# A change to a kernel

A Trainium2 kernel in Tile. Each change is traced through the code before it is run; then its result is given, and at the end why.

## The inputs

From the reference program:

~~~python
D_MODEL = 1024
BATCH = 1
SEQ = 512
DEPTH = 1
D_RNN = 1344
RNN_BLOCKS = 16
RNN_BLOCK_W = D_RNN // RNN_BLOCKS
RNN_CONV_W = 4
LRU_C = 8.0
N_HEADS = 16
N_KV = 4
HEAD_DIM = 64
GROUP = N_HEADS // N_KV
CMP_LEN = 32
CMP_STRIDE = 16
CMP_HIDDEN = 128
SEL_LEN = 64
N_SELECT = 16
WINDOW = 512
Q_BLOCK = 64
D_FF = 3 * D_MODEL
FFN_CONV_W = 3
EPS = 1e-6
NEG = -1e30
FORCE = 1e6
kernel_name = 'hybrid_rglru_nsa_convffn'
_drawn_inputs = setup_inputs
def setup_inputs(seed: int = 0) -> dict:
    key = jax.random.key(seed)
    k = jax.random.split(key, 28)
    def nrm(kk, shape, scale):
        return jax.random.normal(kk, shape, jnp.float32) * scale
    d, hd = D_MODEL, HEAD_DIM
    n_in = 2 * D_RNN + N_HEADS * hd + 6 * N_KV * hd + 3 * N_HEADS + 2 * d
    u = jax.random.uniform(k[9], (D_RNN,), jnp.float32, 0.9, 0.999)
    sg = u ** (1.0 / LRU_C)
    lam = jnp.log(sg) - jnp.log1p(-sg)
    return {
        'x': nrm(k[0], (BATCH, SEQ, d), 1.0),
        'norm1_g': 1.0 + nrm(k[1], (d,), 0.02),
        'w_in': nrm(k[2], (d, n_in), d ** -0.5),
        'rnn_conv_w': nrm(k[3], (RNN_CONV_W, D_RNN), RNN_CONV_W ** -0.5),
        'rnn_conv_b': nrm(k[4], (D_RNN,), 0.02),
        'rg_w_a': nrm(k[5], (RNN_BLOCKS, RNN_BLOCK_W, RNN_BLOCK_W), RNN_BLOCK_W ** -0.5),
        'rg_b_a': nrm(k[6], (D_RNN,), 0.02),
        'rg_w_x': nrm(k[7], (RNN_BLOCKS, RNN_BLOCK_W, RNN_BLOCK_W), RNN_BLOCK_W ** -0.5),
        'rg_b_x': nrm(k[8], (D_RNN,), 0.02),
        'lru_lambda': lam,
        'w_rnn_out': nrm(k[10], (D_RNN, d), D_RNN ** -0.5),
        'q_norm_g': 1.0 + nrm(k[11], (hd,), 0.02),
        'k_cmp_norm_g': 1.0 + nrm(k[12], (hd,), 0.02),
        'k_slc_norm_g': 1.0 + nrm(k[13], (hd,), 0.02),
        'k_win_norm_g': 1.0 + nrm(k[14], (hd,), 0.02),
        'cmp_pe_k': nrm(k[15], (CMP_LEN, hd), 0.1),
        'cmp_w1_k': nrm(k[16], (CMP_LEN * hd, CMP_HIDDEN), (CMP_LEN * hd) ** -0.5),
        'cmp_w2_k': nrm(k[17], (CMP_HIDDEN, hd), CMP_HIDDEN ** -0.5),
        'cmp_pe_v': nrm(k[18], (CMP_LEN, hd), 0.1),
        'cmp_w1_v': nrm(k[19], (CMP_LEN * hd, CMP_HIDDEN), (CMP_LEN * hd) ** -0.5),
        'cmp_w2_v': nrm(k[20], (CMP_HIDDEN, hd), CMP_HIDDEN ** -0.5),
        'w_attn_out': nrm(k[21], (N_HEADS * hd, d), (N_HEADS * hd) ** -0.5),
        'w_out': nrm(k[22], (d, d), d ** -0.5),
        'norm2_g': 1.0 + nrm(k[23], (d,), 0.02),
        'w_up': nrm(k[24], (d, 2 * D_FF), d ** -0.5),
        'ffn_conv_w': nrm(k[25], (FFN_CONV_W, 2 * D_FF), FFN_CONV_W ** -0.5),
        'ffn_conv_b': nrm(k[26], (2 * D_FF,), 0.02),
        'w_down': nrm(k[27], (D_FF, d), D_FF ** -0.5),
    }
def setup_inputs(seed=0):
    import zlib
    import numpy as np
    out = dict(_drawn_inputs(seed))
    spreads = {}
    factors = {'norm1_g': 6.662,
     'rg_b_a': 24.75,
     'rg_b_x': 8.0,
     'q_norm_g': 8.0,
     'k_cmp_norm_g': 50.155,
     'k_slc_norm_g': 8.0,
     'k_win_norm_g': 8.0,
     'cmp_pe_k': 8.0,
     'cmp_pe_v': 27.536,
     'norm2_g': 15.532,
     'ffn_conv_b': 15.375,
     'rnn_conv_b': 3.635}
    for name, (base, spread) in spreads.items():
        noise = np.random.default_rng([zlib.crc32(name.encode()), seed]).standard_normal(out[name].shape)
        drawn = base * np.exp(spread * noise) if base else spread * noise
        out[name] = jnp.asarray(drawn.astype(out[name].dtype))
    for name, factor in factors.items():
        out[name] = (out[name] * factor).astype(out[name].dtype)
    return out
~~~

## The kernel

This version passes the check below. Parts that the changes do not touch are left out, as marked.

~~~python
from contextlib import ExitStack
import numpy as np
import concourse.bass as bass
import concourse.tile as tile
from concourse import mybir
F32 = mybir.dt.float32
F32R = mybir.dt.float32r
I32 = mybir.dt.int32
AF = mybir.ActivationFunctionType
ALU = mybir.AluOpType
AX = mybir.AxisListType
PSUM = bass.MemoryType.PSUM
S = 512
D = 1024
D_RNN = 1344
D_FF = 3072
CH = 126
NCH = 11
NEG = -8e30
EPS = 1e-6
KO = D // 128
FC = D_FF // 128
P_G1, P_G2, P_KS, P_KW, P_KC, P_QG = 0, 8, 16, 17, 18, 19
P_CW, P_CB, P_BA, P_BX, P_LAM = 20, 64, 75, 86, 97
P_FW, P_FB = 108, 252
NP_ = 300
C_ID, C_ONE, C_MASK, C_CM, C_C01, C_BO, C_RM = 0, 128, 256, 768, 896, 1024, 1026
NC_ = 1030
MGR_IN = 8
FILLS = [("q", 2), ("q", 3), ("qn", 1), ("mga", 0), ("mga", 1), ("k", 1), ("kf", 2), ("q", 4), ("q", 5), ("qn", 2),
         ("v", 1), ("mga", 2), ("q", 6), ("mga", 3), ("kf", 3), ("q", 7), ("qn", 3)]
FILLS += [("mga", c) for c in range(4, 8)] + [("mgr", c) for c in range(MGR_IN)]
# ... lines 33 to 39 stand in the diff
RT_L = 10
RES = 0
# ... lines 42 to 64 stand in the diff
    p += [("w1v", 0, 1024), ("w1v", 1, 1024), ("q", 1, 1024), ("w2", 0, 192)]
    p += [("v0", 0, 912), ("v0", 1, 912), ("v0", 2, 608)]
    for k, c in FILLS:
        if k == "k":
            p += [("ks", c, 1024), ("kw", c, 1024)]
        elif k == "v":
            p += [("v1", 0, 1024), ("v1", 1, 1024)]
        elif k in ("q", "mga", "mgr"):
            p.append((k, c, 1024))
    p += [("ao", c, 1024) for c in range(8)]
    p += [(k, c, 256 if (k, c) == ("rg", 5) else 1024) for k, c in RNN_STEPS if k not in ("scan", "gelu")]
    for m in range(8):
        p += [("mgr", m, 1024)] * (m >= MGR_IN) + [("ro", 2 * m, 768), ("ro", 2 * m + 1, 640)]
    p += [("wo", c, 1024) for c in range(8)]
    for j in range(FC):
        p += [("up", j, 1024), ("up", FC + j, 1024)]
    p += [("dn", c, 1024) for c in range(24)]
    return p
PLAN = weight_plan()
WIDX = {(n, c): i for i, (n, c, _) in enumerate(PLAN)}
def drain(g):
    while True:
        try:
            next(g)
        except StopIteration as e:
            return e.value
class Kern:
    def __init__(self, tc, nc, a, out, dbg=None):
# ... lines 93 to 98 stand in the diff
        raw = (rp or self.wp).tile([128, 1024], F32, name="wraw", bufs=1 if rp else 2)
        hi = self.wp.tile([128, 1024], F32R, name="whi", bufs=3)
        lo = self.wp.tile([128, 1024], F32R, name="wlo", bufs=3)
        return raw, hi, lo
    def _wprep(self, i, rp=None, pri=WPRI):
        nc = self.nc
        name, c, n = PLAN[i]
        raw, hi, lo = self.wtiles(rp)
        nc.sync.dma_start(raw[:, :n], self.a["w"][i, :, :n])
# ... lines 108 to 113 stand in the diff
        while self.wpos <= min(i + ahead, len(PLAN) - 1):
            self._wprep(self.wpos)
            self.wpos += 1
        return self.wready.pop((name, c))
    def mm3(self, ps, wt, cols, rhs, first, last):
        nc = self.nc
        wh, wl = wt
        xh, xl = rhs
        nc.tensor.matmul(ps, wh[:, cols], xh, start=first, stop=False)
        nc.tensor.matmul(ps, wh[:, cols], xl, start=False, stop=False)
        nc.tensor.matmul(ps, wl[:, cols], xh, start=False, stop=last)
    def proj_g(self, name, c):
        wt = self.w(name, c)
        ps = self.mmps()
        for k in range(KO):
            self.mm3(ps, wt, slice(128 * k, 128 * k + 128), (self.xh[:, k], self.xl[:, k]), k == 0, k == KO - 1)
            yield
        return ps
    def mmps(self):
        if self.early is None:
            return self.ps.tile([128, S], F32, name="mm", bufs=self.mmb)
        tag = EARLY[self.early]
        self.early += 1
        return self.ps.tile([128, S], F32, name="em", tag={"m": "mm", "S": "S"}[tag], bufs={"m": 2, "S": 3}[tag])
    def proj(self, name, c):
        return drain(self.proj_g(name, c))
    def split(self, hi, lo, src):
        self.nc.scalar.copy(hi, src)
        self.nc.vector.tensor_sub(lo, src, hi.bitcast(F32))
    def rsqrt(self, y, m, t):
        v = self.nc.vector
        v.tensor_scalar(y.bitcast(I32), m.bitcast(I32), -0.5, 1597463007.0, op0=ALU.mult, op1=ALU.add)
        v.tensor_mul(t, y, y)
        v.tensor_mul(t, t, m)
        v.scalar_tensor_tensor(t, t, -10.0 / 3, t, ALU.add, ALU.mult)
        v.scalar_tensor_tensor(y, t, 5.0, y, ALU.add, ALU.mult)
# ... lines 150 to 157 left out
    def norm_sq(self, k, x, pool):
# ... lines 159 to 166 left out
        if k == KO - 1:
            self.sqs = [pool.tile([128, S], F32R, name=n) for n in ("sqh", "sql")]
            self.split(*self.sqs, self.sqa)
    def norm_sum(self, msp):
        for n, sq in enumerate(self.sqs):
# ... lines 172 to 178 left out
    def build(self):
        tc, nc, a = self.tc, self.nc, self.a
        tp = lambda name, **kw: tc.tile_pool(name=name, bufs=1, reuse_waits="tile", **kw)
        L = ExitStack()
        with L:
            self.cst = L.enter_context(tp("cst"))
            self.wp = L.enter_context(tp("wp"))
            xp = L.enter_context(tp("xp"))
# ... lines 187 to 190 left out
                    self.mg[n, c] = drp.tile([128, S], F32, name=f"{n}{c}")
            self.pp = self.cst.tile([128, NP_], F32, name="pp")
            self.cc = self.cst.tile([128, NC_], F32, name="cc")
            self.ones = self.cst.tile([128, 128], F32R, name="ones")
            self.rstd = self.cst.tile([128, S], F32, name="rstd")
            self.rstdt = self.cst.tile([128, 4], F32, name="rstdt")
            nc.scalar.dma_start(self.pp, a["pp"])
            self.ident = self.cc[:, C_ID:C_ID + 128]
            self.xh = xp.tile([128, KO, S], F32R, name="xh")
            self.xl = xp.tile([128, KO, S], F32R, name="xl")
            if True:
                R2 = ExitStack()
                with R2:
                    with tp("at") as self.at, ExitStack() as at_ps, tc.manual_schedule(engines={mybir.EngineType.PE}):
                        self.ps = at_ps.enter_context(tp("psA", space=PSUM))
                        self.mmb = 2
                        self.early = 0
                        with tp("ea1", side="right") as self.ea:
                            pss = self.norm1()
                        with tp("ea2", side="right") as self.ea:
                            self.before_heads(pss)
                        self.early = None
                        otp = R2.enter_context(tp("otp", side="right"))
                        self.ot = otp.tile([128, KO, S], F32, name="ot")
                        self.mgo = at_ps.enter_context(tp("mgo"))
                        self.pool_lo = POOL_LO
                        with tp("hd") as self.hd:
                            fills = self.heads()
                        otl = R2.enter_context(tp("otl", side="right"))
                        self.out_split(otl)
                        for _ in fills:
                            self.tick()
                        self.pool_lo = False
                    mgp = L.enter_context(tp("mgp"))
                    self.ma = mgp.tile([128, KO, S], F32, name="ma")
                    PB = ExitStack()
# ... lines 227 to 235 stand in the diff
                        self.mh = self.mr.tile([128, KO, S], F32R, name="mh")
                        self.ml = self.mr.tile([128, KO, S], F32R, name="ml")
                        self.merge()
                        self.xn = mgp.tile([128, KO, S], F32, name="xn", tag="ma")
                        self.w_out()
            with tp("ff") as self.ff:
                self.ffn()
            PB.close()
    def run(self, g):
        while True:
            try:
                next(g)
            except StopIteration as e:
                return e.value
            self.tick()
    def norm1(self):
        nc, a, at = self.nc, self.a, self.ea
        self.queue = []
        x = at.tile([128, KO, S], F32, name="x")
        msp = self.ps.tile([128, S], F32, name="msp", tag="O", bufs=1)
        warm = self.ea.tile([128, S], F32R, name="warm")
        nc.vector.memset(warm.bitcast(F32), 0.0)
        wt = [self.wtiles(), self.wtiles()]
        n = 256
        c = [slice(n * j, n * j + n) for j in range(4)]
        for j in range(4):
            for i in range(2):
                nc.sync.dma_start(wt[i][0][:, c[j]], a["w"][i, :, c[j]])
                nc.sync.dma_start(x[:, 2 * j + i], a["x"][:, 2 * j + i])
        for _ in range(WARM):
            nc.tensor.matmul(msp, warm[:, 0:128], warm, start=True, stop=True)
        nc.vector.memset(self.ones.bitcast(F32), 1.0)
        pss = [self.mmps() for _ in range(2)]
        for j in range(4):
            for i in range(2):
                k = 2 * j + i
                raw, hi, lo = wt[i]
                self.split(hi[:, c[j]], lo[:, c[j]], raw[:, c[j]])
                self.norm_in(k, x[:, k], P_G1)
                if i == 1:
                    for kk in (k - 1, k):
                        for ps, w in zip(pss, wt):
                            self.mm3(ps, w[1:], slice(128 * kk, 128 * kk + 128), (self.xh[:, kk], self.xl[:, kk]),
                                     kk == 0, kk == KO - 1)
                if k == KO - 1:
                    self._wprep(2, self.ea, W2PRI)
                    nc.sync.dma_start(self.cc, a["cc"])
                if k >= SQ_D:
                    self.norm_sq(k - SQ_D, x[:, k - SQ_D], at)
        self.wpos = 2
        self.wpos = 3
        for k in range(KO - SQ_D, KO):
            self.norm_sq(k, x[:, k], at)
        g = self.proj_g("vc", 0)
        for _ in range(NS_L):
            next(g)
        self.norm_sum(msp)
        pss.append(drain(g))
        self.norm_fin(msp, at)
        self.rstd2t = self.cst.tile([128, 4], F32, name="rstd2t")
        def rest():
            pt = self.ps.tile([128, S], F32, name="T", bufs=2)
            for t in range(4):
                nc.tensor.transpose(pt[:, 128 * t:128 * t + 128], self.rstd[:, 128 * t:128 * t + 128], self.ident)
            nc.vector.tensor_copy(self.rstdt, pt.rearrange("p (t c) -> p t c", t=4)[:, :, 0])
            nc.vector.tensor_mul(self.rstd2t, self.rstdt, self.rstdt)
            nc.vector.tensor_scalar(self.rstd2t, self.rstd2t, 1.0 / 64, None, op0=ALU.mult)
        self.later(RT_L, rest)
        return pss
    def before_heads(self, pss):
        nc, at = self.nc, self.at
        self.gkq = self.cst.tile([128, 3], F32, name="gkq")
# ... lines 308 to 321 stand in the diff
        self.run(self.v_pair0())
    def later(self, n, f):
        self.queue.append([n, f])
    def tick(self):
        for e in self.queue:
            e[0] -= 1
        while self.queue and self.queue[0][0] <= 0:
            self.queue.pop(0)[1]()
    def heads(self):
        fills = self.fills()
        due = [0.0, 0]
        def fill(n):
            due[0] += n
            while due[0] >= 1:
                due[0] -= 1
                if due[1] < 128 + 8 * MGR_IN - RES:
                    next(fills, None)
                    due[1] += 1
                self.tick()
        S0 = self.scores(0)
# ... lines 342 to 358 stand in the diff
                            next(nx)
                            fill(1)
                    next(at, None)
                    if step == CMP_AT and h % 4 == 3 and h < 15:
                        self.cmp_scores(h // 4 + 1)
                    for _ in range(ns):
                        next(nx, None)
                    fill(FILL_RATE)
                if h < 15:
                    cur = drain(nx)
                drain(at)
        return fills
    def fills(self):
        nc = self.nc
        for kind, c in FILLS:
            if kind == "q":
                yield from self.q_proj(c)
            elif kind == "qn":
                self.later(QN_L, lambda c=c: self.q_norm(c))
            elif kind == "k":
                yield from self.k_pair(c)
            elif kind == "kf":
                self.later(1, lambda c=c: self.k_fin(c))
            elif kind == "v":
                yield from self.v_pair(c)
            else:
                ps = yield from self.proj_g(kind, c)
                g = self.mgo.tile([128, S], F32, name="mgo", bufs=2)
                nc.vector.tensor_mul(g, ps, self.rstd)
                nc.sync.dma_start(self.mg[kind, c], g)
    def compress_in(self, kind, pss):
        nc, at = self.nc, self.ea
        f = at.tile([128, 4, 8, 35], F32, name="cf", bufs=1)
        nc.sync.dma_start(f[:, :, :, 32:35], self.a["pe" + kind])
        for c in range(2):
# ... lines 394 to 396 left out
            for g in range(2):
                for par in range(2):
                    o = slice(64 * par, 64 * par + 64)
                    i = slice(64 * g, 64 * g + 64)
# ... lines 401 to 406 left out
    def compress_hid(self, kind):
        nc, at = self.nc, self.ea
        ch = getattr(self, "ch" + kind)
        ps = self.mmps()[:, 0:272].rearrange("p (s g i) -> p s g i", s=2, g=4)
        for m in range(16):
            if m % 8 == 0:
                wh, wl = self.w("w1" + kind, m // 8)
            col = slice(128 * (m % 8), 128 * (m % 8) + 128)
# ... lines 415 to 429 left out
        if kind == "k":
            self.hk = at.tile([128, 2, 128], F32R, name="hk")
            self.split(self.hk[:, 0], self.hk[:, 1], hid.rearrange("p g i -> p (g i)"))
# ... lines 433 to 437 left out
    def compress_out(self):
# ... lines 439 to 441 left out
        ps = self.mmps()[:, 0:256].rearrange("p (g d) -> p g d", g=4)
# ... lines 443 to 449 left out
        self.split(self.vc2[:, 0], self.vc2[:, 1], ps)
        yield
        ps = self.mmps()[:, 0:128]
        self.mm3(ps, (w2h, w2l), slice(0, 128), (hk[:, 0], hk[:, 1]), True, True)
# ... lines 454 to 460 left out
        def rest():
# ... lines 462 to 467 left out
            self.split(self.kcs[:, :, 0], self.kcs[:, :, 1], kv)
        self.later(2, rest)
    def head_ms(self, ps, dst):
# ... lines 471 to 479 left out
        self.later(MS_L, rest)
# ... lines 481 to 489 left out
    def k_pair(self, p):
# ... lines 491 to 493 left out
        for x, name in enumerate(("ks", "kw")):
# ... lines 495 to 498 left out
            raws.append(raw)
# ... lines 500 to 515 left out
        self.later(KL1, lambda: scale(0))
        self.later(KL1, lambda: expand(1))
        self.later(KL2, lambda: scale(1))
        self.kraw[p] = raws
    def k_fin(self, g):
# ... lines 521 to 524 left out
        i = slice(64 * (g % 2), 64 * (g % 2) + 64)
        o = slice(64 - i.start, 128 - i.start)
        for x, raw in enumerate(self.kraw[g // 2]):
# ... lines 528 to 531 left out
    def q_proj(self, c):
        nc, at = self.nc, self.at
        ps = yield from self.proj_g("q", c)
# ... lines 535 to 537 left out
        for g in range(2):
            q = at.tile([128, S], F32R, name="qs", bufs=QS_B)
            i = slice(64 * g, 64 * g + 64)
            o = slice(64 - 64 * g, 128 - 64 * g)
# ... lines 542 to 548 left out
    def v_pair0(self):
        nc, at = self.nc, self.at
        n, kk = 304, 3
        pss = [self.ps.tile([128, n], F32, name="v0", tag=t, bufs=b) for t, b in (("S", 3), ("S", 3), ("O", 1), ("S", 3))]
        for k in range(KO):
            if k % kk == 0:
                wh, wl = self.w("v0", k // kk)
            col = slice(n * (k % kk), n * (k % kk) + n)
            for t in range(4):
                tok = slice(128 * t, 128 * t + 128)
# ... lines 559 to 577 left out
    def v_pair(self, p):
        nc, at = self.nc, self.at
        n, kk = 256, 4
        ws = [self.w(f"v{p}", j, ahead=0) for j in range(2)]
        for t in range(4):
            ps = self.ps.tile([128, n], F32, name="mm", bufs=self.mmb)
            for k in range(KO):
                wh, wl = ws[k // kk]
                col = slice(n * (k % kk), n * (k % kk) + n)
                tok = slice(128 * t, 128 * t + 128)
# ... lines 588 to 593 left out
    def cmp_scores(self, g):
        nc, at = self.nc, self.at
        s = self.hd.tile([128, 4, 4, 32], F32, name="cs", bufs=1)
        lo = self.hd.tile([128, 4, 4, 32], F32, name="cl", bufs=1)
        cm = self.cc[:, C_CM:C_CM + 128].rearrange("p (o t i) -> p o t i", o=1, t=4)
        c01 = self.cc[:, C_C01:C_C01 + 128].rearrange("p (t i) -> p t i", t=4)
        for r2 in range(2):
            ps = self.ps.tile([128, 2, 4, 64], F32, name="S", bufs=3)
            for r in range(2):
                q = self.qs[4 * g + 2 * r2 + r]
                for t in range(4):
                    nc.tensor.matmul(ps[:, r, t], q[:, 128 * t:128 * t + 128],
                                     self.kcs[:, g].rearrange("p s i -> p (s i)"), start=True, stop=True)
            hh = slice(2 * r2, 2 * r2 + 2)
            nc.vector.tensor_copy(lo[:, hh], ps[:, :, :, 32:64])
            for r in range(2):
                nc.vector.tensor_tensor(s[:, 2 * r2 + r], ps[:, r, :, 0:32], lo[:, 2 * r2 + r], ALU.add)
        for r in range(4):
            nc.gpsimd.tensor_tensor(s[:, r], s[:, r], cm[:, 0], ALU.add)
        s3 = s.rearrange("p r t i -> p (r t) i")
        l3 = lo.rearrange("p r t i -> p (r t) i")
        m = self.hd.tile([128, 16], F32, name="cmx", bufs=2)
        nc.vector.tensor_reduce(m, s3, axis=AX.X, op=ALU.max)
        b16 = lambda t: t.rearrange("p (a o) -> p a o", o=1).to_broadcast([128, 16, 32])
        rqt = self.hd.tile([128, 4, 4], F32, name="rqt", bufs=2)
        nc.vector.tensor_copy(rqt, self.rq[g].rearrange("p t r -> p r t"))
        nc.gpsimd.tensor_tensor(s3, s3, b16(m), ALU.subtract)
        nc.gpsimd.tensor_tensor(s3, s3, b16(rqt.rearrange("p r t -> p (r t)")), ALU.mult)
        nc.scalar.activation(s3, s3, AF.Exp)
        sm = self.hd.tile([128, 16], F32, name="csm", bufs=2)
        nc.vector.tensor_reduce(sm, s3, axis=AX.X, op=ALU.add)
        nc.vector.reciprocal(sm, sm)
        gv = self.G.rearrange("p t (h x) -> p x h t", x=3)[:, 0, 4 * g:4 * g + 4]
        sm3 = sm.rearrange("p (r t) -> p r t", r=4)
        nc.vector.tensor_tensor(sm3, sm3, gv, ALU.mult)
        for r in range(4):
            nc.gpsimd.tensor_tensor(s[:, r], s[:, r], c01, ALU.mult)
        p = self.hd.tile([128, 4, 4, 32], F32, name="cl", bufs=1)
        nc.gpsimd.tensor_tensor(p.rearrange("p t r i -> p r t i"), s,
                                sm.rearrange("p (r t o) -> p r t o", r=4, o=1).to_broadcast([128, 4, 4, 32]), ALU.mult)
        self.cp = p
    def cmp_probs(self, g):
# ... lines 636 to 642 left out
        with self.tc.high_priority(HPRI):
            self.split(ph, pl, T)
# ... lines 645 to 650 left out
    def scores(self, h):
# ... lines 652 to 661 left out
        for i, xs in ((0, (0, 1)), (1, (0, 1)), (2, (0,)), (3, (0,)), (2, (1,)), (3, (1,))):
# ... lines 663 to 665 left out
            ps = self.ps.tile([128, len(xs), n], F32, name="S", bufs=3)
            nc.tensor.matmul(ps, qt, kh[:, xs[0]:xs[-1] + 1, 0:n], start=True, stop=False)
            nc.tensor.matmul(ps, qt, kl[:, xs[0]:xs[-1] + 1, 0:n], start=False, stop=True)
            for x in xs:
                s[i, x] = self.hd.tile([128, n], F32, name=f"s{i}", bufs=4)
                nc.vector.tensor_tensor_reduce(s[i, x], ps[:, x - xs[0]], mask, 1.0, -3e38, ALU.add, ALU.max,
                                               mx[:, x, i:i + 1])
            if i == 3:
                x = xs[0]
# ... lines 675 to 685 left out
    def attend(self, h, s):
# ... lines 687 to 690 left out
        def pv(lhsT, rhs, q0, last=False):
            for n, r in enumerate(rhs):
# ... lines 693 to 695 left out
        for bank in ([(0, 0)], [(0, 1), (0, 3)], [(1, 0)], [(1, 1), (1, 3)], [(0, 2), (1, 2)]):
# ... lines 697 to 704 left out
            with self.tc.high_priority(HPRI):
                self.split(th, tl, T)
# ... lines 707 to 709 left out
            pend.append([])
            off = 0
            for x, j in bank:
                n = S - 128 * j
                pend[-1].append((self.V[(p, j)][:, 2 * x + g % 2], (th[:, off:off + n], tl[:, off:off + n]), 128 * j))
# ... lines 715 to 723 left out
        o = slice(64 * (h % 2), 64 * (h % 2) + 64)
# ... lines 725 to 727 left out
    def out_split(self, otl):
        self.oh = otl.tile([128, KO, S], F32R, name="oh")
        self.ol = otl.tile([128, KO, S], F32R, name="ol")
        for k in range(KO):
            self.split(self.oh[:, k], self.ol[:, k], self.ot[:, k])
    def attn_out(self):
# ... lines 734 to 737 left out
            self.tab(self.ma[:, k], self.ma[:, k], AF.Sigmoid)
        for m in range(8):
            wt = self.w("ao", m)
            ps = self.ps.tile([128, S], F32, name="mm", bufs=self.mmb)
            for k in range(KO):
                self.mm3(ps, wt, slice(128 * k, 128 * k + 128), (oh[:, k], ol[:, k]), k == 0, k == KO - 1)
            nc.vector.tensor_mul(self.ma[:, m], ps, self.ma[:, m])
    def tab(self, *args, **kw):
        with self.tc.issue_after(self.last_tab.ins):
            self.last_tab = self.nc.scalar.activation(*args, **kw)
    def lru_c8(self):
        nc, rn = self.nc, self.at
        lam = self.pp[:, P_LAM:P_LAM + NCH]
        c8 = self.cst.tile([128, NCH], F32, name="c8")
        t = rn.tile([128, NCH], F32, name="lt")
        y = rn.tile([128, NCH], F32, name="ly")
        s = rn.tile([128, NCH], F32, name="ls")
        v = nc.vector
        v.tensor_scalar(t, lam, -1.0, None, op0=ALU.mult)
        v.tensor_tensor(t, t, lam, ALU.max)
        self.tab(y, t, AF.Exp, scale=-1.0)
        v.tensor_scalar(t, y, 2.0, None, op0=ALU.add)
        v.reciprocal(t, t)
        v.tensor_mul(s, y, t)
        v.tensor_mul(t, s, s)
        v.tensor_scalar(y, t, 2.0 / 19, 2.0 / 17, op0=ALU.mult, op1=ALU.add)
        for n in range(15, 0, -2):
            v.tensor_mul(y, y, t)
            v.tensor_scalar(y, y, 2.0 / n, None, op0=ALU.add)
        v.tensor_mul(y, y, s)
        v.tensor_scalar(t, lam, 0.0, None, op0=ALU.min)
        v.tensor_sub(t, t, y)
        v.tensor_scalar(c8, t, 8.0, None, op0=ALU.mult)
        return c8
    def rnn(self):
# ... lines 773 to 791 stand in the diff
            n = len(xs)
            res = []
            for o in range(n):
                c = 2 * t + o
# ... lines 796 to 807 stand in the diff
                res.append((c, r, iv))
            return res
        def scan(batch):
            av = {}
            for c, r, iv in batch:
# ... lines 813 to 819 stand in the diff
                self.tab(r, r, AF.Sqrt, scale=-1.0)
                nc.vector.tensor_mul(iv, iv, r)
                nc.vector.tensor_tensor_scan(iv, av[c], iv, 0.0, ALU.mult, ALU.add)
                hc[c] = iv
# ... lines 824 to 836 stand in the diff
            if kind == "rx":
                xs[n] = rx(n)
            elif kind == "rg":
                hs[n] = gates(n, [xs[c] for c in range(2 * n, min(2 * n + 2, NCH))])
            elif kind == "scan":
                scan(sum((hs[t] for t in range(2 * n, 2 * n + 2)), []))
            elif kind == "rgate":
                rgate(n)
            else:
                gelu(range(4 * n, min(4 * n + 4, NCH)))
    def merge(self):
        nc, mr = self.nc, self.mr
        for m in range(8):
            sg = mr.tile([128, S], F32, name="sg", bufs=3)
            if m < MGR_IN:
                nc.sync.dma_start(sg, self.mg["mgr", m])
            else:
                pg = self.proj("mgr", m)
                nc.vector.tensor_mul(sg, pg, self.rstd)
            ws = [self.w("ro", 2 * m), self.w("ro", 2 * m + 1)]
            nc.scalar.activation(sg, sg, AF.Sigmoid)
# ... lines 858 to 864 stand in the diff
            self.split(self.mh[:, m], self.ml[:, m], sg)
    def w_out(self):
        nc, mr = self.nc, self.mr
        msp = self.ps.tile([128, S], F32, name="misc")
        for m in range(8):
            wt = self.w("wo", m)
            ps = self.ps.tile([128, S], F32, name="mm", bufs=self.mmb)
            for k in range(KO):
                self.mm3(ps, wt, slice(128 * k, 128 * k + 128), (self.mh[:, k], self.ml[:, k]), k == 0, k == KO - 1)
            xr = mr.tile([128, S], F32, name="xr", bufs=2)
            nc.sync.dma_start(xr, self.a["x"][:, m])
            nc.vector.tensor_add(self.xn[:, m], ps, xr)
        for m in range(8):
            self.norm_in(m, self.xn[:, m], P_G2)
        for m in range(8):
            self.norm_sq(m, self.xn[:, m], mr)
        self.norm_sum(msp)
        self.norm_fin(msp, mr)
    def ffn(self):
        nc, ff = self.nc, self.ff
        fh = ff.tile([128, FC, S], F32R, name="fh")
        fl = ff.tile([128, FC, S], F32R, name="fl")
        pc = lambda base, c: self.pp[:, base + c:base + c + 1]
        nu = 2 * FC
        def up(c):
            ps = self.proj("up", c)
            u = ff.tile([128, S + 2], F32, name="u", bufs=2)
            nc.gpsimd.memset(u[:, 0:2], 0.0)
            nc.vector.tensor_mul(u[:, 2:], ps, self.rstd)
            y = ff.tile([128, S], F32, name="y", bufs=4)
            nc.scalar.activation(y, u[:, 2:], AF.Identity, bias=pc(P_FB, c), scale=pc(P_FW, 2 * nu + c))
            for j in range(2):
                nc.vector.scalar_tensor_tensor(y, u[:, j:j + S], pc(P_FW, j * nu + c), y, ALU.mult, ALU.add)
            return y
        for j in range(FC):
# ... lines 900 to 903 left out
            self.split(fh[:, j], fl[:, j], yg)
        for m in range(8):
            ps = self.ps.tile([128, S], F32, name="mm", bufs=self.mmb)
            for k3 in range(3):
                wt = self.w("dn", 3 * m + k3)
                for k in range(8):
                    kk = 8 * k3 + k
                    self.mm3(ps, wt, slice(128 * k, 128 * k + 128), (fh[:, kk], fl[:, kk]), kk == 0, kk == FC - 1)
# ... lines 912 to 914 left out
def lay_out(i):
    f = np.float32
    w_in = np.asarray(i["w_in"])
    sizes = [D_RNN, D_RNN, 1024] + [256] * 6 + [48, 1024, 1024]
    names = ["rx", "rgate", "q", "kc", "vc", "ks", "vs", "kw", "vw", "ng", "mgr", "mga"]
# ... lines 920 to 925 left out
    chans = [slice(CH * c, min(CH * c + CH, D_RNN)) for c in range(NCH)]
    def pad_cols(w):
        z = np.zeros((w.shape[0], 128), f)
        z[:, :w.shape[1]] = w
        return z
    ro = np.zeros((128, NCH, 1024), f)
    for c, s in enumerate(chans):
        ro[:s.stop - s.start, c] = i["w_rnn_out"][s]
    def gate_block(w, co, ci):
        z = np.zeros((128, 128), f)
        for n in range(16):
            a0, a1 = max(84 * n, chans[ci].start), min(84 * n + 84, chans[ci].stop)
            b0, b1 = max(84 * n, chans[co].start), min(84 * n + 84, chans[co].stop)
            if a0 < a1 and b0 < b1:
                z[a0 - chans[ci].start:a1 - chans[ci].start, b0 - chans[co].start:b1 - chans[co].start] = \
                    w[n, a0 - 84 * n:a1 - 84 * n, b0 - 84 * n:b1 - 84 * n]
        return z
    W = np.zeros((len(PLAN), 128, 1024), f)
    for t, (n, c, cols) in enumerate(PLAN):
        if n in ("rx", "rgate"):
            b = kmaj(pad_cols(wi[n][:, chans[c]]))
        elif n in ("q", "kc", "vc", "ks", "kw", "mgr", "mga"):
            b = kmaj(wi[n][:, 128 * c:128 * c + 128])
        elif n == "v0":
            v = np.concatenate([wi["vs"][:, :128], wi["vw"][:, :128], wi["ng"]], 1)
            b = kmaj(v)[:, 3 * c:3 * c + 3]
        elif n == "v1":
            v = np.concatenate([wi["vs"][:, 128:], wi["vw"][:, 128:]], 1)
            b = kmaj(v)[:, 4 * c:4 * c + 4]
        elif n in ("w1k", "w1v"):
            b = kmaj(np.asarray(i["cmp_w1_" + n[2]]))[:, 8 * c:8 * c + 8]
        elif n == "w2":
            w2k, w2v = np.asarray(i["cmp_w2_k"]), np.asarray(i["cmp_w2_v"])
            b = np.concatenate([w2k, w2k, w2v], 1)
        elif n == "ao":
# ... lines 961 to 967 stand in the diff
        elif n == "wo":
            b = kmaj(np.asarray(i["w_out"])[:, 128 * c:128 * c + 128])
        elif n == "up":
            b = kmaj(np.asarray(i["w_up"])[:, 128 * c:128 * c + 128])
        else:
            m, k3 = divmod(c, 3)
            b = kmaj(np.asarray(i["w_down"])[:, 128 * m:128 * m + 128])[:, 8 * k3:8 * k3 + 8]
        W[t, :, :cols] = b.reshape(128, cols)
    pp = np.zeros((128, NP_), f)
    pp[:, P_G1:P_G1 + 8] = np.asarray(i["norm1_g"]).reshape(8, 128).T
    pp[:, P_G2:P_G2 + 8] = np.asarray(i["norm2_g"]).reshape(8, 128).T
    for col, n in ((P_KS, "k_slc_norm_g"), (P_KW, "k_win_norm_g"), (P_KC, "k_cmp_norm_g"), (P_QG, "q_norm_g")):
        pp[:, col] = np.tile(np.asarray(i[n]), 2)
    for c, s in enumerate(chans):
        n = s.stop - s.start
        for j in range(4):
            pp[:n, P_CW + j * NCH + c] = i["rnn_conv_w"][j, s]
        pp[:n, P_CB + c] = i["rnn_conv_b"][s]
        pp[:n, P_BA + c] = i["rg_b_a"][s]
        pp[:n, P_BX + c] = i["rg_b_x"][s]
        pp[:n, P_LAM + c] = i["lru_lambda"][s]
    nu = 2 * FC
    for j in range(3):
        pp[:, P_FW + j * nu:P_FW + (j + 1) * nu] = np.asarray(i["ffn_conv_w"])[j].reshape(nu, 128).T
    pp[:, P_FB:P_FB + nu] = np.asarray(i["ffn_conv_b"]).reshape(nu, 128).T
    cc = np.zeros((128, NC_), f)
    cc[:, C_ID:C_ID + 128] = np.eye(128)
    cc[:, C_ONE:C_ONE + 128] = 1.0
    ar = np.arange(128)
    cc[:, C_MASK + 384:C_MASK + 512] = np.where(ar[None, :] <= ar[:, None], 0.0, NEG)
    tok = 128 * np.arange(4)[None, :, None] + ar[:, None, None]
    blk = np.arange(32)[None, None, :]
    ok = (16 * blk + 31 <= tok) & (blk < 31)
    cc[:, C_CM:C_CM + 128] = np.where(ok, 0.0, NEG).reshape(128, 128)
    cc[:, C_C01:C_C01 + 128] = ok.reshape(128, 128)
# ... lines 1003 to 1005 left out
    def pe_pad(pe):
        p = np.asarray(pe).reshape(2, 8, 2, 64).transpose(2, 3, 1, 0).reshape(128, 1, 8, 2)
        z = np.zeros((128, 4, 8, 3), f)
        z[..., :2] = p
        return z
    x = np.asarray(i["x"])[0].T.reshape(8, 128, S).transpose(1, 0, 2)
    arrays = {"w": W, "pp": pp, "cc": cc, "pek": pe_pad(i["cmp_pe_k"]), "pev": pe_pad(i["cmp_pe_v"]),
              "x": x}
    return {k: np.ascontiguousarray(v) for k, v in arrays.items()}
def kernel(**inputs):
# ... lines 1016 to 1025 left out
    y = np.asarray(r.results[0]["out_0"])
    return np.ascontiguousarray(y.transpose(1, 0, 2).reshape(D, S).T)[None]
~~~

## The check

Each version is built for the chip and then run in the instruction-level simulator with its race detector on. The run must end, and the outputs must be finite and agree with the reference within bounds. A version can fail by a data race, a semaphore race, a deadlock, NaN or inf, wrong values, a read of memory that it has not written, or a refusal by the build. The simulator fills memory that was never written with NaN and refuses most reads of bytes that still belong to an earlier tile. Tile gives a tile its slot at its first write; tiles of one tag take their slots in the order in which the code first writes them, while other ready work may be reordered; a deadlock over slots is found when the kernel is built. The race detector takes semaphore waits and drains, with what follows from them, as order. Queue order serves between TensorE's matmuls and transposes, except in the row-tile case below; on another engine it does not order a compute instruction's write after an earlier compute instruction's read, whatever the distance. It also counts as data races, when nothing orders them, two engines on one PSUM bank and 32-partition quadrant, reads included; two matmuls from different row tiles of one tiling mode into one bank and quadrant; and two Pool instructions in which different Q7 cores both read or both write the same 16 partitions, the cores being counted from each operand's start partition. A wait on an engine's compute instruction covers its earlier compute instructions. Most reads of SBUF or PSUM bytes last written under another tensor's name are refused, padding included.

## Change 1, to the kernel above

~~~diff
--- before.py
+++ after.py
@@ -33,7 +33,7 @@
 FILL_RATE = 1.85
 LAG = 2
 CSTEP = 4
-PRO = 6
+PRO = 5
 QS_B = 8
 PTH_B = PTL_B = 5
 NS_L = 4
@@ -42,23 +42,26 @@
 SWAP = 0
 WARM = 10
 SQ_D = 2
+ST_B = 4
+R_B = 6
+TM_B = 2
+XC_B = 6
+XH_B = 5
+STQ = "gpsimd"
+EP = 2
 EARLY = "mmSSSmmSSmSm"
 W2PRI = 20
-KL1 = 10
-KL2 = 16
-MS_L = 4
+KL1 = 12
+KL2 = 14
+MS_L = 3
 QN_L = 6
 HPRI = 200
 SCALE = "any"
 WPRI = 0
-CMP_AT = 2
+CMP_AT = 3
 STEPS = (1, 1, 2, 2, 0, 0)
 POOL_LO = True
-RNN_STEPS = [("rx", 0), ("rx", 1), ("rx", 2), ("rg", 0), ("rx", 3), ("rx", 4), ("rg", 1), ("scan", 0),
-             ("rgate", 0), ("rx", 5), ("rgate", 1), ("rgate", 2), ("rgate", 3), ("rx", 6), ("gelu", 0),
-             ("rg", 2), ("rx", 7), ("rx", 8), ("rg", 3), ("scan", 1),
-             ("rx", 9), ("rgate", 4), ("rgate", 5), ("rx", 10), ("rgate", 6), ("rgate", 7), ("gelu", 1),
-             ("rg", 4), ("rg", 5), ("scan", 2), ("rgate", 8), ("rgate", 9), ("rgate", 10), ("gelu", 2)]
+RNN_STEPS = [('rx', 0), ('rx', 1), ('rgate', 0), ('rx', 2), ('rg', 0), ('rx', 3), ('rgate', 1), ('rx', 4), ('rg', 1), ('scan', 0), ('rgate', 2), ('rx', 5), ('rgate', 3), ('rx', 6), ('gelu', 0), ('rg', 2), ('rx', 7), ('rgate', 4), ('rx', 8), ('rg', 3), ('scan', 1), ('rgate', 5), ('rx', 9), ('rgate', 6), ('rx', 10), ('rgate', 7), ('gelu', 1), ('rg', 4), ('rg', 5), ('scan', 2), ('rgate', 8), ('rgate', 9), ('rgate', 10), ('gelu', 2)]
 def weight_plan():
     p = [("kc", 0, 1024), ("kc", 1, 1024), ("vc", 0, 1024), ("vc", 1, 1024)]
     p += [("ks", 0, 1024), ("kw", 0, 1024), ("w1k", 0, 1024), ("w1k", 1, 1024), ("q", 0, 1024)]
@@ -93,6 +96,7 @@
         self.tc, self.nc, self.a, self.out = tc, nc, a, out
         self.dbg = dbg or {}
         self.wpos = 0
+        self.stq = getattr(nc, STQ)
         self.pool_lo = False
         self.wready = {}
     def wtiles(self, rp=None):
@@ -108,6 +112,8 @@
         with self.tc.high_priority(pri):
             nc.scalar.copy(hi[:, :n], raw[:, :n])
             (nc.gpsimd if self.pool_lo else nc.vector).tensor_sub(lo[:, :n], raw[:, :n], hi[:, :n].bitcast(F32))
+        if name == "rg" and n == 1024:
+            self.stq.dma_start(hi[84:126, 512:], lo[84:126, 512:])
         self.wready[(name, c)] = (hi, lo)
     def w(self, name, c, ahead=1):
         i = WIDX[(name, c)]
@@ -227,9 +233,8 @@
                     self.ps = PB.enter_context(tp("psB", space=PSUM))
                     self.mmb = 7
                     self.attn_out()
-                with tp("hgp", side="right") as hgp:
-                    self.hgh = hgp.tile([128, NCH, S], F32R, name="hgh")
-                    self.hgl = hgp.tile([128, NCH, S], F32R, name="hgl")
+                with tp("hgp", side="right") as self.hgp:
+                    self.hgh, self.hgl = {}, {}
                     with tp("rnn") as self.rn:
                         self.rnn()
                     with tp("mrg") as self.mr:
@@ -308,14 +313,18 @@
         nc.vector.tensor_scalar(self.gkq, self.pp[:, P_KS:P_KS + 3], self.pp[:, P_QG:P_QG + 1], None, op0=ALU.mult)
         self.G = at.tile([128, 4, 48], F32, name="G")
         self.kfull, self.kraw, self.qs, self.rq, self.V, self.qms = {}, {}, {}, {}, {}, {}
+        self.pool_lo = EP == 0
         self.run(self.compress_in("k", pss[:2]))
         self.run(self.compress_in("v", pss[2:]))
+        self.pool_lo = EP <= 1
         self.run(self.k_pair(0))
+        self.pool_lo = EP <= 2
         self.run(self.compress_hid("k"))
         self.run(self.q_proj(0))
         self.later(1, lambda: self.k_fin(0))
         self.later(1, lambda: self.k_fin(1))
         self.run(self.compress_hid("v"))
+        self.pool_lo = EP <= 3
         self.run(self.q_proj(1))
         self.later(4, lambda: self.q_norm(0))
         self.run(self.compress_out())
@@ -342,17 +351,17 @@
         for _ in range(6):
             next(S0, None)
             fill(1)
+        self.cmp_scores(0)
         cur = drain(S0)
         fill(PRO)
         self.last_tab = self.last_exp
         self.c8 = self.lru_c8()
-        self.cmp_scores(0)
         if True:
             for h in range(16):
                 nx = self.scores(h + 1) if h < 15 else iter(())
                 at = self.attend(h, cur)
                 for step, ns in enumerate(STEPS):
-                    if step == CSTEP and h % 4 == 0:
+                    if step == (CSTEP if h else CSTEP + 1) and h % 4 == 0:
                         self.cmp_probs(h // 4)
                     if h == 0 and step == 0:
                         for _ in range(SWAP):
@@ -773,19 +782,24 @@
         nc, rn = self.nc, self.rn
         pc = lambda base, c: self.pp[:, base + c:base + c + 1]
         c8 = self.c8
-        hs, hc = {}, {}
+        hs, hc, st = {}, {}, {}
         def rx(c):
             ps = self.proj("rx", c)
             u = rn.tile([128, S + 3], F32, name="u", bufs=2)
             nc.gpsimd.memset(u[:, 0:3], 0.0)
             nc.vector.tensor_mul(u[:, 3:], ps, self.rstd)
-            xc = rn.tile([128, S], F32, name="xc", bufs=5)
+            xc = rn.tile([128, S], F32, name="xc", bufs=XC_B)
             nc.scalar.activation(xc, u[:, 3:], AF.Identity, bias=pc(P_CB, c), scale=pc(P_CW, 3 * NCH + c))
             for j in range(3):
                 nc.vector.scalar_tensor_tensor(xc, u[:, j:j + S], pc(P_CW, j * NCH + c), xc, ALU.mult, ALU.add)
-            xch = rn.tile([128, S], F32R, name="xch", bufs=4)
-            xcl = rn.tile([128, S], F32R, name="xcl", bufs=4)
+            xch = rn.tile([128, S], F32R, name="xch", bufs=XH_B)
+            xcl = rn.tile([128, S], F32R, name="xcl", bufs=XH_B)
             self.split(xch, xcl, xc)
+            if (c ^ 1) < NCH:
+                st[c ^ 1] = rn.tile([128, S], F32R, name="st", bufs=ST_B)
+                i = slice(0, 42) if c % 2 else slice(84, 126)
+                for j, x in ((0, xch), (2, xch), (1, xcl)):
+                    self.stq.dma_start(st[c ^ 1][42 * j:42 * j + 42], x[i])
             return xc, xch, xcl
         def gates(t, xs):
             wt = self.w("rg", t)
@@ -796,12 +810,13 @@
                 pss = []
                 for gi in range(2):
                     ps = self.ps.tile([128, S], F32, name="mm", bufs=self.mmb)
-                    for i in range(n):
-                        b = (gi * n + o) * n + i
-                        self.mm3(ps, wt, slice(128 * b, 128 * b + 128), xs[i][1:], i == 0, i == n - 1)
+                    b = gi * n + o
+                    self.mm3(ps, wt, slice(128 * b, 128 * b + 128), xs[o][1:], True, n == 1)
+                    if n == 2:
+                        nc.tensor.matmul(ps, wt[0][0:126, 512 + 128 * b:640 + 128 * b], st[c][0:126], start=False, stop=True)
                     pss.append(ps)
-                r = rn.tile([128, S], F32, name="r", bufs=6)
-                iv = rn.tile([128, S], F32, name="iv", bufs=6)
+                r = rn.tile([128, S], F32, name="r", bufs=R_B)
+                iv = self.hgp.tile([128, S], F32, name="iv", tag=f"h{c}")
                 self.tab(r, pss[0], AF.Sigmoid, bias=pc(P_BA, c))
                 self.tab(iv, pss[1], AF.Sigmoid, bias=pc(P_BX, c))
                 nc.vector.tensor_mul(iv, iv, xs[o][0])
@@ -813,7 +828,7 @@
                 av[c] = rn.tile([128, S], F32, name="a", bufs=4)
                 self.tab(av[c], r, AF.Exp, scale=c8[:, c:c + 1])
                 self.tab(r, r, AF.Tanh, scale=c8[:, c:c + 1])
-                tm = rn.tile([128, S], F32, name="tm", bufs=2)
+                tm = rn.tile([128, S], F32, name="tm", bufs=TM_B)
                 nc.vector.tensor_mul(tm, av[c], av[c])
                 nc.vector.scalar_tensor_tensor(r, tm, 1.0, r, ALU.add, ALU.mult)
             for c, r, iv in batch:
@@ -824,13 +839,16 @@
         gs = {}
         def rgate(c):
             ps = self.proj("rgate", c)
-            gs[c] = rn.tile([128, S], F32, name="g", bufs=4)
+            gs[c] = self.hgp.tile([128, S], F32, name="g", tag=f"l{c}")
             nc.vector.tensor_mul(gs[c], ps, self.rstd)
         def gelu(cs):
             for c in cs:
                 self.tab(gs[c], gs[c], AF.Gelu_apprx_tanh)
-                nc.vector.tensor_mul(gs[c], gs[c], hc[c])
-                self.split(self.hgh[:, c], self.hgl[:, c], gs[c])
+                hg = rn.tile([128, S], F32, name="hg", bufs=2)
+                nc.vector.tensor_mul(hg, gs[c], hc[c])
+                self.hgh[c] = self.hgp.tile([128, S], F32R, name="hgh", tag=f"h{c}")
+                self.hgl[c] = self.hgp.tile([128, S], F32R, name="hgl", tag=f"l{c}")
+                self.split(self.hgh[c], self.hgl[c], hg)
         xs = {}
         for step in RNN_STEPS:
             kind, n = step
@@ -858,7 +876,7 @@
             ps = self.ps.tile([128, S], F32, name="mm", bufs=self.mmb)
             for c in range(NCH):
                 kk = c % 6
-                self.mm3(ps, ws[c // 6], slice(128 * kk, 128 * kk + 128), (self.hgh[:, c], self.hgl[:, c]),
+                self.mm3(ps, ws[c // 6], slice(128 * kk, 128 * kk + 128), (self.hgh[c], self.hgl[c]),
                          c == 0, c == NCH - 1)
             nc.vector.tensor_mul(sg, ps, sg)
             nc.vector.tensor_add(sg, sg, self.ma[:, m])
@@ -961,7 +979,14 @@
             b = kmaj(np.asarray(i["w_attn_out"])[:, 128 * c:128 * c + 128])
         elif n == "rg":
             cs = range(2 * c, min(2 * c + 2, NCH))
-            b = np.stack([gate_block(np.asarray(i[w]), co, ci) for w in ("rg_w_a", "rg_w_x") for co in cs for ci in cs], 1)
+            b = [gate_block(np.asarray(i[w]), co, co) for w in ("rg_w_a", "rg_w_x") for co in cs]
+            if len(cs) == 2:
+                for w in ("rg_w_a", "rg_w_x"):
+                    for co in cs:
+                        z = gate_block(np.asarray(i[w]), co, co ^ 1)
+                        k = slice(84, 126) if co % 2 else slice(0, 42)
+                        b.append(np.concatenate([z[k], z[k], z[k], np.zeros((2, 128), f)]))
+            b = np.stack(b, 1)
         elif n == "ro":
             m, half = divmod(c, 2)
             b = ro[:, 6 * half:6 * half + 6, 128 * m:128 * m + 128]
~~~

### Trace

**Step 1. The diff, in order.**
- `PRO` 6→5: one fill fewer before head 0.
- New constants `ST_B`, `R_B`, `TM_B`, `XC_B`, `XH_B`, `STQ`, `EP`. `KL1`, `KL2`, `MS_L` and `CMP_AT` move.
- `RNN_STEPS` is reordered, which also reorders `PLAN`.
- `self.stq` is `nc.gpsimd`.
- `_wprep`: for full "rg" weights, a DMA copies `lo[84:126, 512:]` over `hi[84:126, 512:]`.
- `hgp`: two large tiles become dicts of [128,512] tiles under tags `h{c}` and `l{c}`.
- `pool_lo` is set during `before_heads`.
- `cmp_scores(0)` moves before `drain(S0)`; `cmp_probs(0)` goes to step 5.
- `rx` fills an `st` tile by three DMAs; `gates` uses one stacked matmul for the cross term.
- `iv`, `g` and `hg` change pools and tags; `merge` indexes the dicts; `lay_out` repacks "rg".

**Step 2. Does the packed block algebra hold?** CH=126 and blocks are 84 wide, so a chunk pair covers 252 channels, which is three blocks. The even chunk holds block 3t and the first 42 rows of block 3t+1 (local 84:126). The odd chunk holds the other 42 (local 0:42) and block 3t+2. The cross input of an even output is therefore odd rows 0:42, and that of an odd output is even rows 84:126. `lay_out` has `k = slice(84, 126) if co % 2 else slice(0, 42)`. `rx(c)` fills `st[c ^ 1]` from `slice(0, 42) if c % 2 else slice(84, 126)`. For c=0, st[1] takes rows 84:126; for c=1, st[0] takes 0:42. Both agree with the weights.

**Step 3. Stacked precision.** `st` rows: j=0 is `xch`, j=1 (42:84) is `xcl`, j=2 (84:126) is `xch`. Weight rows 0:126 hold z[k] three times; in `hi`, rows 84:126 are replaced by `lo`. The one matmul gives wh·xh + wh·xl + wl·xh, the same three terms as `mm3`. The two zero rows bring the stack to 128, and only 0:126 is read.

**Step 4. Column indices.** For n=2 the diagonal b = 2·gi+o runs 0..3, columns 0..511, in the list order (a,co0),(a,co1),(x,co0),(x,co1). The cross block is `512 + 128 * b`, last end 1024. For t=5, n=1: b=gi, 256 columns, matching the 256 in `PLAN`. The guard `n == 1024` skips its DMA, and `(c ^ 1) < NCH` skips st for c=10. Accumulation flags: `mm3(..., True, n == 1)` and then `stop=True` for n=2, so one group opens and closes in one PSUM tile.

**Step 5. Is the `hi` overwrite ordered?** `tensor_sub` reads all of `hi` and writes `lo` before the DMA in code order. The DMA reads `lo` and writes `hi`, so Tile records write-after-read against the subtract, write-after-write against the copy, and read-after-write for `lo`. The stacked `rg` matmuls, which read columns from 512 on, come later in the code and wait for the DMA. Those closing edges are dependency edges, not queue order.

**Step 6. Is the DMA legal with F32R?** The Trainium skill's DMA page says a float32r source is read as float32, so a float32r destination casts, and a cast is allowed only from GpSimd. `STQ = "gpsimd"` meets that. Dim 0 carries the 42 partitions and the rows are contiguous.

**Step 7. `st` slots and reads.** Tiles arrive as st1, st0, st3 (rx 0–2), then rg 0 reads st0 and st1. Next st2, st5 (rx 3,4), then rg 1 reads st2 and st3. The fifth, st5, takes the slot of st0 or st1, whose reader is rg 0, earlier in code. Middle: st4, st7, then rg 2 reads 4 and 5. Last: st8 at rx 9, then rg 4. At most three are live of four. Each is fully written over 0:126 before its gate.

**Step 8. Other rotations and step order.** Live `xc`/`xch`/`xcl` tiles peak at three (chunks 2, 3, 4 before rg 1) of 6 and 5. `r` holds four until each scan, of six. gelu 0 needs rgate 0–3 and scan 0, all before it; gelu 1 has rgate 4–7 and scan 1; gelu 2 has rgate 8–10 and scan 2. All eleven `rx` and `rgate` entries are present. Weights are requested in `PLAN` order, since both use the same list.

**Step 9. Shared tags in `hgp`: can hgh deadlock on iv?** `iv` (tag `h{c}`) is last read by `tensor_mul(hg, gs[c], hc[c])`. `hgh[c]` is first written in the `split` after it, and that split reads only `hg`. `gs[c]` (tag `l{c}`) is also last read by that multiply, before `hgl[c]` is written. No new tile's write feeds an old tile's reader, so the slot waits are acyclic. `merge` reads fully written [128,512] tiles.

**Step 10. Space.** `hgp` stays 22 × 2048 bytes. `rn` loses iv 6 and g 4, and gains xc, xch, xcl one each, st 4 and hg 2: ten out, nine in. The sum falls by 2 KiB.

**Step 11. `pool_lo` early.** With EP=2 it becomes True after `k_pair(0)`. The subtract then runs on GpSimd over SBUF operands all starting at partition 0, as `_wprep` already does during heads; no PSUM is involved.

**Step 12. The moved `cmp_scores(0)`.** It reads `qs[0..3]`, `kcs`, `rq[0]` and `G`. `q_proj(0)`, `q_proj(1)`, `compress_out` and `v_pair0` all precede heads. `q_norm(0)` is due in 4 ticks and the kcs closure in 2; all of `v_pair0` and six `fill(1)` ticks follow. Where `v_pair0` writes `G` and how often it yields are left out, so this is not settled fully. S banks: even if S0 held one pending tile, two more make three, the `bufs=3` limit, and a fourth comes only after S0's readers in code.

**Step 13. `cmp_probs(0)` at step 5.** `STEPS` has six entries, so index 5 exists, and it runs before that step's `next(at)`. The point where `attend` takes the compressed probabilities is among left-out lines. Five banks precede its tail, so a use in the tail would be late enough. The second `cl` tile is read at h=0, well before the next `lo` at h=3.

**Step 14. Delays.** The queue is FIFO, so KL1=12 and KL2=14 keep scale/expand order, and `k_fin` stays behind them. `k_pair(0)` is followed by `compress_hid` and `q_proj(0)`. For pair 1, the projections end near fill 48, while scores(8) starts at h=7, near fill 88. `CMP_AT=3` still precedes `cmp_probs` at step 4 of head 4.

**Step 15. Weighing.** No printed line yields a fault. The riskiest new access is the in-place patch of `hi`; the subtract's earlier read and the later matmuls bracket it through tracked dependencies, and the GpSimd queue makes the cast legal. Remaining doubt lies in the unseen consumers of `cmp_probs(0)` and the early `cmp_scores(0)`. The forecast is a pass.

Verdict before the run: it passes the check (chance of passing: 79 in 100).

### Result

The version passed the check.

## Why change 1 passed

A near version was refused by the build:

~~~text
ValueError: only gpsimd can initiate dmas that cast (dtypes that differ, or float32r to float32r), but attempted to cast in_=AP(tensor=Tile(name='xch_4687', shape=VecI64([128, 512]), dtype=dt.float32r, base_partition=0, manual_sbuf_range=None, manual_base_name=None, donated_from=None), offset=43008, ap=[[512, 42], [1, 512]], const_val=None, runtime_checks=(), dep_tracking_offset=None) to out=AP(tensor=Tile(name='st_4691', shape=VecI64([128, 512]), dtype=dt.float32r, base_partition=0, manual_sbuf_range=None, manual_base_name=None, donated_from=None), offset=0, ap=[[512, 42], [1, 512]], const_val=None, runtime_checks=(), dep_tracking_offset=None)
[cut]
~~~

From that version to this one (the hunks that bear on the fault; 5 others are left out):

~~~diff
--- before.py
+++ after.py
@@ -43,9 +43,10 @@
 WARM = 10
 SQ_D = 2
-ST_B = 2
+ST_B = 4
+R_B = 6
 TM_B = 2
-XC_B = 4
-XH_B = 3
-STQ = "sync"
+XC_B = 6
+XH_B = 5
+STQ = "gpsimd"
 EP = 2
 EARLY = "mmSSSmmSSmSm"
@@ -803,5 +799,5 @@
                 st[c ^ 1] = rn.tile([128, S], F32R, name="st", bufs=ST_B)
                 i = slice(0, 42) if c % 2 else slice(84, 126)
-                for j, x in enumerate((xch, xcl, xch)):
+                for j, x in ((0, xch), (2, xch), (1, xcl)):
                     self.stq.dma_start(st[c ^ 1][42 * j:42 * j + 42], x[i])
             return xc, xch, xcl
~~~

The easiest place to break is the float32r copying by DMA: `self.stq.dma_start(st[c ^ 1][42 * j:42 * j + 42], x[i])` and the patch `self.stq.dma_start(hi[84:126, 512:], lo[84:126, 512:])`. Source and destination are both F32R. The Trainium skill's DMA page states that a float32r source is read as float32, so a float32r destination always casts, and casting is for GpSimd only. `STQ = "gpsimd"`, through `self.stq = getattr(nc, STQ)`, meets that rule.

The near version had `STQ = "sync"`. Its message, "only gpsimd can initiate dmas that cast (dtypes that differ, or float32r to float32r)", names an `xch` source at offset 43008, which is 84 × 512, and an `st` destination at offset 0. That is the j=0 copy of an even chunk. Its other differences, such as `ST_B = 2` and `XH_B = 3`, were never reached by a simulation; not run.

The rest holds by code. Each `st` tile has rows 0:126 written by three copies, and the matmul reads `st[c][0:126]`. The `iv` and `g` slots are freed by `nc.vector.tensor_mul(hg, gs[c], hc[c])`, which stands before the first writes of `hgh` and `hgl`.

On a chip. No chip run of this version is shown, and a pass in the simulator leaves that open.

The trace in hindsight. The forecast was right. Step 6 decided it, naming the rule that refused the near version.

Step 1, "`iv`, `g` and `hg` change pools and tags": only `iv` and `g` move; `hg` is a new tile in `rn`, as step 10 counts it.

Step 8, "`r` holds four until each scan": scan 2 has three, chunks 8, 9 and 10; six slots still suffice.
Step 9, "that split reads only `hg`": its `tensor_sub` also reads the new `hgh[c]`; the slot order stands.

The other counts recompute: ten tiles out and nine in, three live `st`, fill 48 against about 88. Steps 12 and 13 rested partly on left-out lines (`v_pair0`, `attend`); the pass settles both for this simulator run.

To carry over. When a change adds a DMA whose source and destination are both accessed as float32r, check which engine issues it: float32r to float32r still counts as a cast, and only GpSimd may start a DMA that casts.
